# A change to a kernel

A Trainium2 kernel in raw Bass. Each change is traced through the code before it is run; then its result is given, and at the end why.

## The inputs

From the reference program:

~~~python
D_MODEL = 1024
BATCH = 1
SEQ = 512
DEPTH = 1
MLA_HEADS = 8
MLA_NOPE = 64
MLA_ROPE = 32
MLA_V = 64
MLA_QK = MLA_NOPE + MLA_ROPE
MLA_Q_RANK = 384
MLA_KV_RANK = 256
ROPE_THETA = 10000.0
NSA_HEADS = 8
NSA_KV_HEADS = 2
NSA_GROUP = NSA_HEADS // NSA_KV_HEADS
NSA_HEAD_DIM = 64
N_BRANCH = 3
CMP_BLOCK = 32
CMP_STRIDE = 16
CMP_HIDDEN = 128
SEL_BLOCK = 64
SEL_TOP_N = 16
WINDOW = 512
FORCE_SCORE = 1e4
REL_BUCKETS = 32
REL_MAX_DIST = 128
D_FF = 4 * D_MODEL
Q_BLOCK = 128
SEL_Q_BLOCK = 64
EPS = 1e-6
MLA_OUT = MLA_HEADS * MLA_V
NSA_OUT = NSA_HEADS * NSA_HEAD_DIM
MIX_WIDTH = MLA_OUT + NSA_OUT
IN_SPLIT_SIZES = (MLA_Q_RANK, MLA_KV_RANK, MLA_ROPE, NSA_HEADS * NSA_HEAD_DIM,
                  2 * N_BRANCH * NSA_KV_HEADS * NSA_HEAD_DIM, N_BRANCH * NSA_HEADS)
D_IN = sum(IN_SPLIT_SIZES)
kernel_name = "hymba_mla_nsa_hybrid_block"
_drawn_inputs = setup_inputs
def setup_inputs(seed: int = 0) -> dict:
    key = jax.random.key(seed)
    ks = jax.random.split(key, 21)
    L = DEPTH
    def nrm(k, shape, scale):
        return jax.random.normal(k, shape, jnp.float32) * scale
    def gain(k, shape):
        return 1.0 + 0.01 * jax.random.normal(k, shape, jnp.float32)
    return {
        "x": nrm(ks[0], (BATCH, SEQ, D_MODEL), 1.0),
        "ln1_g": gain(ks[1], (L, D_MODEL)),
        "w_in": nrm(ks[2], (L, D_MODEL, D_IN), D_MODEL ** -0.5),
        "mla_cq_norm_g": gain(ks[3], (L, MLA_Q_RANK)),
        "mla_ckv_norm_g": gain(ks[4], (L, MLA_KV_RANK)),
        "mla_w_uq": nrm(ks[5], (L, MLA_Q_RANK, MLA_HEADS * MLA_QK), MLA_Q_RANK ** -0.5),
        "mla_w_ukv": nrm(ks[6], (L, MLA_KV_RANK, MLA_HEADS * (MLA_NOPE + MLA_V)), MLA_KV_RANK ** -0.5),
        "mla_q_gain": gain(ks[7], (L, MLA_QK)),
        "mla_k_gain": gain(ks[8], (L, MLA_QK)),
        "nsa_q_gain": gain(ks[9], (L, NSA_HEAD_DIM)),
        "nsa_k_gain": gain(ks[10], (L, N_BRANCH, NSA_HEAD_DIM)),
        "nsa_cmp_pe": nrm(ks[11], (L, 2, CMP_BLOCK, NSA_HEAD_DIM), 0.1),
        "nsa_cmp_w1": nrm(ks[12], (L, 2, CMP_BLOCK * NSA_HEAD_DIM, CMP_HIDDEN), (CMP_BLOCK * NSA_HEAD_DIM) ** -0.5),
        "nsa_cmp_w2": nrm(ks[13], (L, 2, CMP_HIDDEN, NSA_HEAD_DIM), CMP_HIDDEN ** -0.5),
        "rel_bias": nrm(ks[14], (REL_BUCKETS, NSA_HEADS), 0.5),
        "grp_norm_mla": gain(ks[15], (L, MLA_OUT)),
        "grp_norm_nsa": gain(ks[16], (L, NSA_OUT)),
        "w_o": nrm(ks[17], (L, MIX_WIDTH, D_MODEL), MIX_WIDTH ** -0.5),
        "ln2_g": gain(ks[18], (L, D_MODEL)),
        "w_up": nrm(ks[19], (L, D_MODEL, D_FF), D_MODEL ** -0.5),
        "w_down": nrm(ks[20], (L, D_FF, D_MODEL), D_FF ** -0.5),
    }
def setup_inputs(seed=0):
    import zlib
    import numpy as np
    out = dict(_drawn_inputs(seed))
    spreads = {}
    factors = {'ln1_g': 4.749,
     'mla_cq_norm_g': 8.0,
     'mla_ckv_norm_g': 7.623,
     'mla_q_gain': 8.0,
     'mla_k_gain': 8.0,
     'nsa_q_gain': 8.0,
     'nsa_k_gain': 8.0,
     'grp_norm_mla': 8.0,
     'grp_norm_nsa': 8.0,
     'ln2_g': 7.643}
    for name, (base, spread) in spreads.items():
        noise = np.random.default_rng([zlib.crc32(name.encode()), seed]).standard_normal(out[name].shape)
        drawn = base * np.exp(spread * noise) if base else spread * noise
        out[name] = __import__('jax').numpy.asarray(drawn.astype(out[name].dtype))
    for name, factor in factors.items():
        out[name] = (out[name] * factor).astype(out[name].dtype)
    return out
~~~

## The kernel

This version passes the check below. Parts that the changes do not touch are left out, as marked.

~~~python
from contextlib import ExitStack
import concourse.bass as bass
import numpy as np
from concourse import mybir
F32 = mybir.dt.float32
F32R = mybir.dt.float32r
ALU = mybir.AluOpType
ACT = mybir.ActivationFunctionType
AX = mybir.AxisListType
P = 128
D_MODEL, SEQ, D_FF = 1024, 512, 4096
NT = SEQ // P
KD = D_MODEL // P
HEADS = 8
NOPE, ROPE, QK, VD = 64, 32, 96, 64
Q_RANK, KV_RANK = 384, 256
# ... lines 17 to 21 left out
EPS = 1e-6
# ... lines 23 to 33 left out
N_UP = D_FF // P
RAW, RING = 3, 5
STARTED = 4
PAIRS = (N_UP - STARTED) // 2
STEPS = N_UP // 4
# ... lines 39 to 50 left out
    def add(what, count, width, split=True, first=0):
        out.extend((what, i, width, split) for i in range(first, count))
# ... lines 53 to 75 left out
PIECES = weight_pieces()
PIECE_AT = {(what, i): n for n, (what, i, _, _) in enumerate(PIECES)}
X_AGAIN = PIECE_AT["w1", 3]
APART = PIECE_AT["up", 0]
SPLIT_AT = {n: m for m, n in enumerate(n for n, p in enumerate(PIECES) if p[3] and n != APART)}
SPLITS = list(SPLIT_AT)
N_WEIGHTS = PIECE_AT["P", 0]
G_AT = ["G3", "G4", "G1", "G7"]
COPIES = {}
SP_COPIES = list(range(9, 25))
# ... lines 86 to 92 stand in the diff
TAP = CMP_STRIDE + SEQ + CMP_STRIDE
NEAR = 640
# ... lines 95 to 101 left out
    def mark(self, key=0):
        self.count += self.step
        self.known[self.name, key] = self.count
        return self.sem, self.step
    def at(self, key=0):
        return self.sem, self.known.get((self.name, key), self.step)
UNITS = [("mla", t, h) for t in range(NT) for h in range(HEADS)]
# ... lines 109 to 150 left out
def last_user(piece):
    what, i, _, _ = PIECES[piece]
# ... lines 153 to 204 left out
for _kind, _ in OUTS:
# ... lines 206 to 219 left out
def build(nc, a, out, known):
    with ExitStack() as ctx:
        base = (nc.sbuf_base + 63) // 64 * 64
        top = [base]
        def place(name, cols, dt=F32, at=None, parts=P):
            off = top[0] if at is None else at
            if at is None:
                top[0] += cols * 4
            assert off + cols * 4 <= nc.sbuf_usable_end, (name, off)
            return nc.alloc_sbuf_tensor_at(name, [parts, cols], dt, offset=off)[:, :]
        def psum(name):
            return ctx.enter_context(nc.psum_tensor(name, [P, 512], F32))[:, :]
        def signal(name, step=1):
            return Signal(nc, ctx, name, known, step)
        x_pad = place("x", NT * (D_MODEL + 4)).rearrange("p (t d) -> p t d", t=NT)
        x, x_eps, x_square = x_pad[:, :, 0:D_MODEL], x_pad[:, :, D_MODEL:D_MODEL + 1], x_pad[:, :, 0:D_MODEL + 1]
        raw = place("raw", RAW * 1024).rearrange("p (s n) -> p s n", s=RAW)
        w_hi = place("w_hi", RING * 1024, F32R).rearrange("p (s n) -> p s n", s=RING)
        w_lo = place("w_lo", RING * 1024, F32R).rearrange("p (s n) -> p s n", s=RING)
        act_hi = place("act_hi", KD * SEQ, F32R).rearrange("p (k s) -> p k s", k=KD)
# ... lines 240 to 245 left out
        r_nk = top[0]
# ... lines 247 to 271 left out
        c_row = place("c_row", NT * (Q_RANK + KV_RANK), at=r_mla + 4096).rearrange("p (t n) -> p t n", t=NT)
# ... lines 273 to 277 left out
        c_lo = place("c_lo", 5 * SEQ, F32R, at=r_bias + 5 * SEQ * 4).rearrange("p (k s) -> p k s", k=5)
        x_later = place("x_t", (NT - 1) * D_MODEL, at=r_work).rearrange("p (t k s) -> p t k s", t=NT - 1, k=KD)
# ... lines 280 to 285 stand in the diff
        qk_out = place("qk_out", HEADS * QK, at=base + 6144)
        qk_sq = place("qk_sq", HEADS * QK, at=base + 9216)
# ... lines 288 to 323 left out
        g_tmp = [place(f"g_tmp{e}", 512, at=at).rearrange("p (k s) -> p k s", k=4)
# ... lines 325 to 327 left out
        def halves_of(n):
            if n == APART:
                return apart_hi, apart_lo
            m = SPLIT_AT[n] % RING
            return w_hi[:, m, :], w_lo[:, m, :]
        def quads(tile, width=4):
            return tile.rearrange("p (c n) -> p c n", c=width)
        def job_halves(d):
# ... lines 336 to 338 left out
            k, cols = ((0, 0), (4, 2 * P), (0, 2 * P))[d - RING]
# ... lines 340 to 350 left out
        def rows_factor(g):
            if g in G_AT:
                return g_all[:, G_AT.index(g), 0, :, :], g_all[:, G_AT.index(g), 1, :, :]
# ... lines 354 to 360 stand in the diff
            return n_q[:, :, (2 + half) * P:(3 + half) * P]
        def pair_slots(p):
# ... lines 363 to 386 left out
        ss_ln, rs_ln = stat(NT), stat(NT)
# ... lines 388 to 394 left out
        neg_rs, gain1 = stat(NT), stat(KD)
        banks = [psum(f"bank{i}") for i in range(8)]
# ... lines 397 to 403 stand in the diff
        consts_in, gainc_in, gain1_in = signal("consts_in", 16), signal("gainc_in", 16), signal("gain1_in", 16)
        onehot_in, vec_out = signal("onehot_in", 16), signal("vec_out", 16)
# ... lines 406 to 409 left out
        hi_done, lo_done = signal("hi_done"), signal("lo_done")
        piece_used, taps_used = signal("piece_used"), signal("taps_used")
        dense_done, turned = signal("dense_done"), signal("turned")
        scores, mixed = signal("scores"), signal("mixed")
        pair_hi, pair_lo = signal("pair_hi"), signal("pair_lo")
        squares, copied, turn_hi = signal("squares"), signal("copied"), signal("turn_hi")
# ... lines 416 to 418 left out
        summed, scaled, turn_lo = signal("summed"), signal("scaled"), signal("turn_lo")
        lows, dve_pt, o_used = signal("lows"), signal("dve_pt"), signal("o_used")
        mixed_last = signal("mixed_last")
        dve_step, x2_done, sq_done, factor_lo = signal("dve_step"), signal("x2_done"), signal("sq_done"), signal("factor_lo")
        part_in, factor_diff, job_used = signal("part_in"), signal("factor_diff"), signal("job_used")
        rows_kept, g_kept, g_sum, g_hi, g_lo, uv_done = signal("rows_kept"), signal("g_kept"), signal("g_sum"), signal("g_hi"), signal("g_lo"), signal("uv_done")
        weight_diff, pair_kept, pair_out, pair_relu = signal("weight_diff"), signal("pair_kept"), signal("pair_out"), signal("pair_relu")
        y_done = signal("y_done")
        rsqrt_done, pool_step, roped = signal("rsqrt_done"), signal("pool_step"), signal("roped")
        mix_done = signal("mix_done")
        vec_dram = nc.dram_tensor("bias_by_distance", [HEADS, VEC], F32, kind="Internal").ap()
        sums_dram = nc.dram_tensor("down_sums", [len(SUM_JOBS), P, 1024], F32, kind="Internal").ap()
# ... lines 431 to 436 left out
        def raw_free(n):
            what, i, _, split = PIECES[n]
# ... lines 439 to 447 left out
        def used_by(n):
            what, i, _, _ = PIECES[n]
# ... lines 450 to 472 left out
        def pair_banks(p):
            x_, z_ = (D, S)[p % 2]
            return x_, z_, T[p % 2][:, 0:2 * P]
        def latent_bank(t):
            return (S + O)[t]
# ... lines 478 to 500 left out
        def copy_quadrants(engine, kind, k):
            if kind == "up":
                engine.dma_start(up_sums[k], a["w_pairs"][k // 2, 0]).then_inc(*up_copied[k // BATCH].mark(k))
# ... lines 504 to 521 stand in the diff
                    sp.wait_ge(*raw_free(n - RAW))
                if what == "quad" and n + 1 - RAW >= PIECE_AT["quad", (0, 0)]:
                    j = PIECES[n - RAW]
                    if j[0] == "quad":
                        sp.wait_ge(*dve_step.at(("w_diff", j[1][1])))
                if what == "sum" and PIECES[n - RAW][0] == "quad":
                    sp.wait_ge(*dve_step.at(("w_diff", PIECES[n - RAW][1][1])))
                if what == "sum":
                    k = SUM_JOBS.index(i)
                    sp.wait_ge(*sum_added[k % 4].at(k))
                    source = sums_dram[k]
                elif what in ("A", "B"):
                    k = 2 * i + int(what == "B")
                    sp.wait_ge(*up_added[k // BATCH].at(BATCH * (k // BATCH) + BATCH - 1))
# ... lines 536 to 542 stand in the diff
                if n == X_AGAIN:
                    sp.wait_ge(*turned.at(("orow", "mla", NT - 1)))
                    for t in range(2):
                        sp.dma_start(x[:, t, :], a["x"][t * P:(t + 1) * P, :]).then_inc(*x_back.mark(t))
                if n == PIECE_AT["wo", 5]:
                    sp.wait_ge(*mixed.at(LAST_OF[OUTS.index(("win", 3))]))
                    for t in range(2, NT):
                        sp.dma_start(x[:, t, :], a["x"][t * P:(t + 1) * P, :]).then_inc(*x_rest.mark(t))
                if n == 4:
                    sp.dma_start(gain_c, a["gain_c"]).then_inc(*gainc_in.mark())
                if n == 6:
                    sp.dma_start(consts[:, P:CONST_LOADED], a["consts"][:, P:]).then_inc(*consts_in.mark())
# ... lines 555 to 563 left out
            sp.wait_ge(*y_out.at(Y_ORDER[-1]))
        @block.gpsimd
        def _(pool):
            pool.memset(half_neg, -0.5).then_inc(*pool_step.mark("half"))
            pool.memset(x_eps, (D_MODEL * EPS) ** 0.5).then_inc(*pool_step.mark("eps"))
# ... lines 569 to 571 left out
            def rsqrt(key, out_, in_, width, after=None):
                pool.tensor_scalar(in_, in_, 1.0 / width, EPS, ALU.mult, ALU.add).then_inc(*pool_step.mark(("ms", key)))
                pool.wait_ge(*pool_step.at(("ms", key)))
                n = in_.shape[1]
# ... lines 576 to 582 stand in the diff
            pool.dma_start(onehot, a["onehot"]).then_inc(*onehot_in.mark("table"))
            def latent_rsqrt(b, t):
                c, width = (t, Q_RANK) if b == "cq" else (NT + t, KV_RANK)
                pool.wait_ge(*squares.at((b, t)))
# ... lines 587 to 590 left out
            pool.tensor_scalar(const("g_q"), const("g_q"), -float(QK) ** -0.5, 1.0, ALU.mult, ALU.mult).then_inc(*pool_step.mark("gq"))
            pool.tensor_scalar(const("g_nq"), const("g_nq"), -float(HD) ** -0.5, 1.0, ALU.mult, ALU.mult).then_inc(*pool_step.mark("gnq"))
# ... lines 593 to 699 left out
                pool.tensor_tensor(rs_ln[:, t:t + 1], ss_ln[:, t:t + 1], half_neg[:, 0:1], ALU.pow).then_inc(*rsqrt_done.mark(("ln2", t)))
# ... lines 701 to 712 left out
            for p in range(PAIRS):
                pool.wait_ge(*dense_done.at(("A", p)))
                add_half(2 * p)
                pool.wait_ge(*dense_done.at(("B", p)))
                add_half(2 * p + 1)
            for h in range(2 * PAIRS, 2 * len(SUM_JOBS)):
                pool.wait_ge(*job_free(1 + (h - 2 * PAIRS) * 5 // 4))
# ... lines 720 to 731 stand in the diff
                    act.wait_ge(*used_by(SPLITS[SPLIT_AT[n] - RING]))
                if PIECES[n][0] == "wo":
                    act.wait_ge(*consts_in.at())
                    for j, gain in enumerate(group_gains(n)):
                        ins = act.activation(hi[:, 512 * j:512 * j + 512], raw[:, n % RAW, 512 * j:512 * j + 512], ACT.Copy, scale=gain)
                elif PIECES[n][0] in IN_BLOCKS:
                    if n == 0:
# ... lines 739 to 744 stand in the diff
                else:
                    ins = act.activation(hi[:, 0:width], raw[:, n % RAW, 0:width], ACT.Copy)
                ins.then_inc(*hi_done.mark(n))
            def after(group):
                for n in SPLIT_AFTER.get(group, ()):
                    split_hi(n)
            def to_hi(key, dst, cols, width):
# ... lines 752 to 755 left out
                act.activation(dst, src, ACT.Copy).then_inc(*turn_hi.mark(key))
            def ln1_square(t):
                act.wait_ge(*x_in[t].at())
# ... lines 759 to 795 stand in the diff
                act.wait_ge(*dense_done.at(key))
                act.wait_ge(*squares.at(("ckv", t - 1) if t else ("cq", NT - 1)))
                act.activation(square[:, KV_RANK:KV_RANK + ROPE], bank[:, KV_RANK:KV_RANK + ROPE], ACT.Square, scale=rs, accum_out=ss_kr[:, t:t + 1]).then_inc(*squares.mark(("kr", t)))
                act.activation(square[:, 0:KV_RANK], bank[:, 0:KV_RANK], ACT.Square, scale=rs, accum_out=ss_c[:, NT + t:NT + t + 1]).then_inc(*squares.mark(key))
                act.activation(kr[:, t, :], bank[:, KV_RANK:KV_RANK + ROPE], ACT.Copy, scale=rs).then_inc(*copied.mark(("kr", t)))
                act.activation(c_row[:, t, Q_RANK:], bank[:, 0:KV_RANK], ACT.Copy, scale=rs).then_inc(*copied.mark(key))
# ... lines 802 to 812 stand in the diff
            split_hi(SPLITS[10])
            latent_hi("cq", 2)
# ... lines 815 to 911 left out
            def pair_his(n):
                if n in PAIR_KEYS:
                    t = PAIR_KEYS[n]
                    cols = slice(t * P, (t + 1) * P)
# ... lines 916 to 959 left out
            def ln_his(t, halves=range(2)):
                for half in halves:
                    to_hi(("ln2", t, half), act_hi[:, 4 * half:4 * half + 4, t * P:(t + 1) * P], 4, P)
# ... lines 963 to 1010 left out
            def factor_hi_of(g, a):
                act.wait_ge(*g_sum.at((g, a)))
                if g == "G6":
                    act.wait_ge(*dense_done.at(("up", STARTED - 1)))
                act.activation(rows_factor(g)[0][:, :, a * P:(a + 1) * P], g_part(g, a), ACT.Copy).then_inc(*g_hi.mark((g, a)))
# ... lines 1016 to 1025 left out
            def keep(p):
                if p >= 2:
                    act.wait_ge(*pair_out.at(("diagonal", p - 2)))
                act.wait_ge(*dense_done.at(("A", p)))
                act.activation(pair_sum(p), pair_banks(p)[1].rearrange("p (h s) -> p h s", h=2), ACT.Copy).then_inc(*pair_kept.mark(p))
# ... lines 1031 to 1033 left out
            def diagonal_square(p):
                act.wait_ge(*pair_out.at(("diagonal", p)))
                squared(("diagonal", p), diagonal(p), -1.0)
# ... lines 1037 to 1051 stand in the diff
                act.wait_ge(*dense_done.at(key))
                act.activation(a_all[:, f, :], up_bank(f), ACT.Relu).then_inc(*relu_done.mark(f))
                act.wait_ge(*relu_done.at(f))
# ... lines 1055 to 1098 left out
        def _(dve):
            def split_lo(n):
                width, (hi, lo) = PIECES[n][2], halves_of(n)
                dve.wait_ge(*hi_done.at((n, 0) if PIECES[n][0] in IN_BLOCKS else n))
                if PIECES[n][0] == "wo":
                    for j, gain in enumerate(group_gains(n)):
                        cols = slice(512 * j, 512 * j + 512)
                        ins = dve.scalar_tensor_tensor(lo[:, cols], raw[:, n % RAW, cols], gain,
                                                       hi[:, cols].bitcast(F32), ALU.mult, ALU.subtract)
                elif PIECES[n][0] in IN_BLOCKS:
# ... lines 1109 to 1114 stand in the diff
                else:
                    ins = dve.tensor_tensor(lo[:, 0:width], raw[:, n % RAW, 0:width],
                                            hi[:, 0:width].bitcast(F32), ALU.subtract)
                ins.then_inc(*lo_done.mark(n))
            def after(group):
                for n in SPLIT_AFTER.get(group, ()):
                    split_lo(n)
            def to_lo(key, dst, hi, cols):
                dve.wait_ge(*turn_hi.at(key))
                src = TD[bank_of("T", key)][:, 0:cols * P].rearrange("p (k s) -> p k s", k=cols)
# ... lines 1125 to 1135 stand in the diff
                    dve.wait_ge(*turned.at(("ln2", t + 2, 1)))
                ins = dve.scalar_tensor_tensor(ln2_row[:, t % 2, cols], x[:, t, cols], rs_ln[:, t:t + 1], gain_ln2[:, cols], ALU.mult, ALU.mult)
                if cols.stop == D_MODEL:
                    ins.then_inc(*scaled.mark(("ln2", t)))
            def ln_lows(t, name, halves=range(2)):
                for half in halves:
                    if name == "ln2" and t >= 2:
                        dve.wait_ge(*rows_kept.at((t, half)))
                    to_lo((name, t, half), act_lo[:, 4 * half:4 * half + 4, t * P:(t + 1) * P],
                          act_hi[:, 4 * half:4 * half + 4, t * P:(t + 1) * P], 4)
# ... lines 1146 to 1160 stand in the diff
                dve.tensor_copy(bias_vec[:, lo:hi], TD[bank_of("T", ("vec", j))][32 * j:32 * j + 8, 0:hi - lo]).then_inc(*dve_step.mark(f"vec{j}"))
# ... lines 1162 to 1179 stand in the diff
            latent_lo("cq", 1)
            for j in range(4):
# ... lines 1182 to 1189 left out
            def head_sums(name, t):
                n = QK if name == "uq" else NOPE
                dve.wait_ge(*squares.at((name, t, 1)))
# ... lines 1193 to 1357 left out
            def pair_los(n):
                if n - 1 in PAIR_KEYS:
                    t = PAIR_KEYS[n - 1]
                    cols = slice(t * P, (t + 1) * P)
# ... lines 1362 to 1368 left out
                if n - 1 in PAIR_QUERIES:
                    t = PAIR_QUERIES[n - 1]
                    dst = q_pairs[t % 2]
                    cols = slice(t * P, (t + 1) * P)
# ... lines 1373 to 1516 left out
            dve.wait_ge(*rsqrt_done.at(("mix", 1, 0)))
            dve.wait_ge(*turned.at(("mix", 1, 2)))
            dve.tensor_scalar(mix_row[:, 1, :], o_nsa[:, 0, :], rs_mix[:, NT:NT + 1], None, ALU.mult).then_inc(*mixed_last.mark())
            def factor_sum(g, a):
# ... lines 1521 to 1528 stand in the diff
                    ins = dve.tensor_tensor(dst, late(0), late(1), ALU.subtract)
                elif g == "G4":
                    dve.tensor_copy(dst, early(0)).then_inc(*g_kept.mark(a))
                    dve.wait_ge(*g_kept.at(a))
                    ins = dve.tensor_tensor(dst, early(1), dst, ALU.subtract)
                elif g == "G6":
                    ins = dve.scalar_tensor_tensor(dst, early(0), -1.0, late(0), ALU.mult, ALU.subtract)
                else:
                    ins = dve.scalar_tensor_tensor(dst, early(1), -1.0, late(1), ALU.mult, ALU.subtract)
                ins.then_inc(*g_sum.mark((g, a)))
            def factor_low(g, a):
                hi, lo = (h[:, :, a * P:(a + 1) * P] for h in rows_factor(g))
                dve.wait_ge(*g_hi.at((g, a)))
                dve.tensor_tensor(lo, g_part(g, a), hi.bitcast(F32), ALU.subtract).then_inc(*g_lo.mark((g, a)))
# ... lines 1543 to 1554 left out
            def cross_out(p):
                x_, _, _ = pair_banks(p)
                dve.wait_ge(*pair_kept.at(p))
                dve.tensor_tensor(cross(p), halves(x_)[:, ::-1, :], pair_sum(p), ALU.add).then_inc(*pair_out.mark(("cross", p)))
            def first_out(p):
                w_ = pair_banks(p)[2]
                z = pair_sum(p)
                dve.wait_ge(*dense_done.at(("D", p)))
# ... lines 1563 to 1565 left out
            def diagonal_out(p):
                x_, _, _ = pair_banks(p)
                dve.wait_ge(*dense_done.at(("B", p)))
                dve.wait_ge(*pair_out.at(("first", p)))
                dve.tensor_tensor(diagonal(p), halves(x_), pair_sum(p), ALU.add).then_inc(*pair_out.mark(("diagonal", p)))
            def row_diffs(i):
# ... lines 1572 to 1601 stand in the diff
            after(("up", 2))
            diff_lo(1)
            after(("up", 3))
            def weight_difference(i):
                for q in (0, 3):
                    n = PIECE_AT["quad", (q, i)]
                    dve.wait_ge(*raw_in[n % RAW].at(n))
                if i:
                    dve.wait_ge(*lo_done.at(("m1", i - 1)))
                else:
                    dve.wait_ge(*dense_done.at(("D", PAIRS - 2)))
                n = PIECE_AT["quad", (0, i)]
                dve.tensor_tensor(w_diff, quads(raw[:, n % RAW, :]), quads(raw[:, (n + 1) % RAW, :]), ALU.subtract).then_inc(*dve_step.mark(("w_diff", i)))
# ... lines 1615 to 1721 left out
        def _(pe):
# ... lines 1723 to 1737 left out
            def piece(what, i):
                n = PIECE_AT[what, i]
                pe.wait_ge(*lo_done.at(n))
                return halves_of(n)
# ... lines 1742 to 1774 left out
            def expand(name, t, c):
# ... lines 1776 to 1785 left out
                ins.then_inc(*dense_done.mark(key))
            def turn_heads(name, t):
                pe.wait_ge(*roped.at((name, t)))
                for half in range(2):
                    turn((name, t, half), [qk_out[:, (4 * half + h) * QK:(4 * half + h + 1) * QK] for h in range(4)],
                         (copied, ("turned", (name, t, half))))
# ... lines 1792 to 1803 stand in the diff
                    ins.then_inc(*dense_done.mark((name, t)))
                elif t == NT - 1:
# ... lines 1806 to 1818 left out
            for n in (512, 512, 256):
                pe.matmul(latent_bank(NT - 1)[:, 0:n], warm[:, 0:P], warm[:, 0:n], start=True, stop=True)
# ... lines 1821 to 1828 stand in the diff
                for t in range(NT):
                    latent_part("ckv", i, t)
# ... lines 1831 to 1836 left out
            def query_part(i, t):
                if i == 0:
                    pe.wait_ge(*copied.at(("ckv", t)))
# ... lines 1840 to 1921 left out
            def mix_pair(n):
                kind, t, _ = UNITS[n]
# ... lines 1924 to 1992 left out
            def project_out(g, t, c, j):
                key = ("wo", g, t, c)
                if j == 0:
                    take("D", key, (x2_done, (g, t, c)))
                    pe.wait_ge(*turn_lo.at(("mix", g, t)))
# ... lines 1998 to 2003 left out
                                (h[:, k * 512:(k + 1) * 512], l[:, k * 512:(k + 1) * 512]), j == 0 and k == 0, j == 1 and k == 1)
                if j:
# ... lines 2006 to 2011 stand in the diff
                for k in ks:
                    ws = slice(k * P, (k + 1) * P)
                    pe.matmul(dst, h[:, ws], act_hi[:, k, cols], start=k == 0, stop=False)
                    pe.matmul(dst, h[:, ws], act_lo[:, k, cols], start=False, stop=False)
                    ins = pe.matmul(dst, l[:, ws], act_hi[:, k, cols], start=False, stop=k == KD - 1)
                return ins
            last = len(UNITS)
            for n in range(last + 10):
# ... lines 2020 to 2048 left out
                    project_out(*job)
                for t in (3, 2):
                    if n - N_MLA == LN2_AT[t][2]:
# ... lines 2052 to 2074 stand in the diff
                for k in range(KD // 2):
                    pe.matmul(dst, h[:, k * P:(k + 1) * P], g_h[:, k, :], start=start and k == 0, stop=False, skip_group_check=onto)
                    pe.matmul(dst, h[:, k * P:(k + 1) * P], g_l[:, k, :], start=False, stop=False, skip_group_check=onto)
                    ins = pe.matmul(dst, l[:, k * P:(k + 1) * P], g_h[:, k, :], start=False, stop=k == KD // 2 - 1, skip_group_check=onto)
# ... lines 2079 to 2101 stand in the diff
                    pe.wait_ge(*g_sum.at(("G6", 0)))
                pe.wait_ge(*lo_done.at(("d", p)))
                pair_product(w_, d_halves[p % 2], "G1").then_inc(*dense_done.mark(("D", p)))
            def last_products(p):
                x_ = pair_banks(p)[0]
                if p == 0:
                    pe.wait_ge(*g_lo.at(("G7", 0)))
                    pe.wait_ge(*g_lo.at(("G6", 0)))
# ... lines 2110 to 2112 left out
                pair_product(x_[:, 0:2 * P], (h[:, 512:1024], l[:, 512:1024]), "G7", start=False, onto=True).then_inc(*dense_done.mark(("B", p)))
            def job(d):
# ... lines 2115 to 2120 left out
                closes, onto = i == STEPS - 1, m in ("m6", "m7")
                for t in range(2):
# ... lines 2123 to 2150 left out
                                    (h[:, ws, :], l[:, ws, :]), opens and j == 0, closes and j == 1, onto)
                    if i == STEPS - 1:
# ... lines 2153 to 2159 stand in the diff
                    own_products(p + 1)
                else:
# ... lines 2162 to 2174 left out
    half = ROPE // 2
# ... lines 2176 to 2184 left out
    return np.eye(P, dtype=np.float32), mask, rope.reshape(P, -1), onehot
def kernel(**inputs):
# ... lines 2187 to 2192 left out
    weights = np.zeros((N_WEIGHTS, P, 1024), np.float32)
    for n, (what, i, width, _) in enumerate(PIECES[:N_WEIGHTS]):
        if what in IN_BLOCKS:
            block = np.concatenate([w_in[:, lo:lo + m] for lo, m in IN_BLOCKS[what]], axis=1)
            part = chunks(block[2 * i * P:2 * (i + 1) * P])
        elif what in ("uq", "ukv"):
            part = v["mla_w_" + what][0][i * P:(i + 1) * P]
        elif what == "w1":
            part = chunks(v["nsa_cmp_w1"][0, i // 2, 8 * P * (i % 2):8 * P * (i % 2 + 1)])
        elif what == "wo":
            k, c = 4 * (i // 4) + 2 * (i % 2), i // 2 % 2
            part = chunks(w_o[k * P:(k + 2) * P, 512 * c:512 * (c + 1)])
        else:
            part = chunks(w_up[:, i * P:(i + 1) * P])
        weights[n, :, 0:width] = part.reshape(P, width)
    up = w_up.reshape(2, KD // 2, P, N_UP, P).transpose(3, 2, 0, 1, 4)[STARTED:].reshape(PAIRS, 2, P, 2, 512)
# ... lines 2209 to 2219 left out
    x_t = v["x"][0].reshape(NT, P, KD, P).transpose(0, 3, 2, 1).reshape(NT, P, D_MODEL)
# ... lines 2221 to 2227 left out
    for _ in range(2):
        nc = bacc.Bacc("TRN2", target_bir_lowering=False, num_devices=1)
        ins = {k: nc.dram_tensor(k, x.shape, mybir.dt.from_np(x.dtype), kind="ExternalInput").ap() for k, x in arrays.items()}
# ... lines 2231 to 2234 left out
~~~

## The check

Each version is built for the chip and then run in the instruction-level simulator with its race detector on. The run must end, and the outputs must be finite and agree with the reference within bounds. A version can fail by a data race, a semaphore race, a deadlock, NaN or inf, wrong values, a read of memory that it has not written, or a refusal by the build. The simulator fills memory that was never written with NaN and refuses most reads of bytes that still belong to an earlier tile.

## Change 1, to the kernel above

~~~diff
--- before.py
+++ after.py
@@ -86,7 +86,8 @@
 COPIES_ALL = [("up", k) for k in range(2 * PAIRS)] + [("down", k) for k in range(len(SUM_JOBS))]
 for _n, _copy in zip(SP_COPIES, COPIES_ALL):
     COPIES.setdefault(_n, []).append(_copy)
-TURNED_AT = {0: [(0, 0)], 2: [(1, 0), (2, 0), (3, 0)], 3: [(0, 1)], 4: [(1, 1), (2, 1), (3, 1)]}
+X_PARTS = {t: [(0, 2), (2, 4), (4, 8)] if t == 0 else [(0, 4), (4, 8)] for t in range(NT)}
+TURNED_AT = {0: [(0, 0)], 1: [(0, 1)], 2: [(1, 0), (2, 0), (3, 0)], 3: [(0, 2)], 4: [(1, 1), (2, 1), (3, 1)]}
 ROWS_AT = {4: (0, 1), 5: (2, 3)}
 UNIT_COPIES = {2 * _i: _copy for _i, _copy in enumerate(COPIES_ALL[len(SP_COPIES):])}
 Y_ORDER = [(0, 1), (1, 1), (2, 0), (3, 0), (2, 1), (3, 1), (0, 0), (1, 0)]
@@ -280,6 +281,7 @@
         x_first = place("x_first", D_MODEL, at=r_mk + 24576).rearrange("p (k s) -> p k s", k=KD)
         x_t = [x_first] + [x_later[:, t, :, :] for t in range(NT - 1)]
         ln_sq = place("ln_sq", D_MODEL + 1, at=r_mk + 16384)
+        ln_sq_v = place("ln_sq_v", D_MODEL, at=r_nk)
         ln2_row = place("ln2_row", 2 * D_MODEL, at=r_mk).rearrange("p (b n) -> p b n", b=2)
         ln2_sq = place("ln2_sq", D_MODEL + 1, at=r_mk + 8192)
         qk_row = place("qk_row", 2 * HEADS * QK, at=base).rearrange("p (b n) -> p b n", b=2)
@@ -354,7 +356,7 @@
             k, cols = {"B11": (0, 0), "B22": (4, 2 * P), "G6": (0, 2 * P)}[g]
             return act_hi[:, k:k + 4, cols:cols + 2 * P], act_lo[:, k:k + 4, cols:cols + 2 * P]
         def g_part(g, a):
-            return g_tmp[{"G1": 0, "G4": 1, "G7": 2, "G3": 3, "G6": 5 - a}[g]]
+            return g_tmp[{"G1": 0, "G4": 1, "G7": 2, "G3": 5 - 2 * a, "G6": 5 - a}[g]]
         def kept_rows(t, half):
             if t == NT - 1:
                 return bias[:, 0:4, half * P:(half + 1) * P]
@@ -397,7 +399,8 @@
         D, T, S, O = banks[0:2], banks[2:4], banks[4:6], banks[6:8]
         TD = T + D
         x_in = [signal(f"x_in{t}", 16) for t in range(NT)]
-        xt_in = [[signal(f"xt_in{t}{half}", 16) for half in range(2)] for t in range(NT)]
+        xt_in = [[signal(f"xt_in{t}{part}", 16) for part in range(len(X_PARTS[t]))] for t in range(NT)]
+        first_half_in = signal("first_half_in", 16)
         x_back, x_rest = signal("x_back", 16), signal("x_rest", 16)
         raw_in = [signal(f"raw_in{s}", 16) for s in range(RAW)]
         ident_in = signal("ident_in", 16)
@@ -504,18 +507,17 @@
             else:
                 m, step = SUM_JOBS[k]
                 engine.dma_start(sums_dram[k], a["w_down"][SUMS[m][0], step]).then_inc(*sum_copied[k // 8].mark(k))
-        first_piece_in = raw_in[0].mark(0)
         block = ctx.enter_context(nc.Block())
         @block.sync
         def _(sp):
             def load_x(t):
                 sp.dma_start(x[:, t, :], a["x"][t * P:(t + 1) * P, :]).then_inc(*x_in[t].mark())
-            def load_turned(t, half):
-                ks = slice(4 * half, 4 * half + 4)
-                sp.dma_start(x_t[t][:, ks, :], a["x_t"][t].rearrange("p (k s) -> p k s", k=KD)[:, ks, :]).then_inc(*xt_in[t][half].mark())
+            def load_turned(t, part):
+                ks = slice(*X_PARTS[t][part])
+                sp.dma_start(x_t[t][:, ks, :], a["x_t"][t].rearrange("p (k s) -> p k s", k=KD)[:, ks, :]).then_inc(*xt_in[t][part].mark())
             for n, (what, i, width, split) in enumerate(PIECES):
-                for t, half in TURNED_AT.get(n, ()):
-                    load_turned(t, half)
+                for t, part in TURNED_AT.get(n, ()):
+                    load_turned(t, part)
                 for t in ROWS_AT.get(n, ()):
                     load_x(t)
                 if n >= RAW:
@@ -536,7 +538,11 @@
                     source = up_sums[k]
                 else:
                     source = a["w_pairs"][i, 0] if what == "P" else a["w_down"][i[0], i[1]] if what == "quad" else a["weights"][n, :, 0:width]
-                if n:
+                if n == 0:
+                    half = width // 2
+                    sp.dma_start(raw[:, 0, 0:half], source[:, 0:half]).then_inc(*first_half_in.mark())
+                    sp.dma_start(raw[:, 0, half:width], source[:, half:width]).then_inc(*raw_in[0].mark(0))
+                else:
                     sp.dma_start(raw[:, n % RAW, 0:width], source).then_inc(*raw_in[n % RAW].mark(n))
                 for copy in COPIES.get(n, ()):
                     copy_quadrants(sp, *copy)
@@ -576,7 +582,7 @@
                 pool.tensor_tensor(out_, in_, half_neg[0:in_.shape[0], 0:n], ALU.pow).then_inc(*rsqrt_done.mark(key))
             pool.wait_ge(*pool_step.at("half"))
             for t in range(NT):
-                pool.wait_ge(*squares.at(("ln1", t)))
+                pool.wait_ge(*(dve_step if t % 2 else squares).at(("ln1", t)))
                 pool.tensor_tensor(rs_ln[:, t:t + 1], ss_ln[:, t:t + 1], half_neg[:, 0:1], ALU.pow).then_inc(*rsqrt_done.mark(("ln1", t)))
             pool.wait_ge(*rsqrt_done.at(("ln1", NT - 1)))
             pool.tensor_scalar(neg_rs, rs_ln, -1.0, 1.0, ALU.mult, ALU.mult).then_inc(*pool_step.mark("neg"))
@@ -720,12 +726,14 @@
                 add_half(h)
         @block.scalar
         def _(act):
-            act.dma_start(raw[:, 0, 0:PIECES[0][2]], a["weights"][0, :, 0:PIECES[0][2]]).then_inc(*first_piece_in)
             act.dma_start(gain1, a["ln1_g"]).then_inc(*gain1_in.mark())
             act.dma_start(ident, a["consts"][:, 0:P]).then_inc(*ident_in.mark())
             def split_hi(n):
                 width, hi = PIECES[n][2], halves_of(n)[0]
-                act.wait_ge(*raw_in[n % RAW].at(n))
+                if n == 0:
+                    act.wait_ge(*first_half_in.at())
+                else:
+                    act.wait_ge(*raw_in[n % RAW].at(n))
                 if n == APART:
                     act.wait_ge(*mix_done.at((0, NT - 1)))
                 elif SPLIT_AT[n] >= RING:
@@ -739,6 +747,8 @@
                         act.wait_ge(*gain1_in.at())
                     for j, gain in enumerate(norm_gains(n)):
                         cols = slice(j * width // 2, (j + 1) * width // 2)
+                        if n == 0 and j:
+                            act.wait_ge(*raw_in[0].at(0))
                         ins = act.activation(hi[:, cols], raw[:, n % RAW, cols], ACT.Copy, scale=gain)
                         if j == 0:
                             ins.then_inc(*hi_done.mark((n, 0)))
@@ -759,37 +769,34 @@
                 if t == 0:
                     act.wait_ge(*pool_step.at("eps"))
                 if t:
-                    act.wait_ge(*squares.at(("ln1", t - 1)))
+                    act.wait_ge(*squares.at(("ln1", 0)))
                 act.activation(ln_sq, x_square[:, t, :], ACT.Square, scale=D_MODEL ** -0.5, accum_out=ss_ln[:, t:t + 1]).then_inc(*squares.mark(("ln1", t)))
-            def ln1_hi(t, half):
-                act.wait_ge(*xt_in[t][half].at())
-                act.activation(act_hi[:, 4 * half:4 * half + 4, t * P:(t + 1) * P], x_t[t][:, 4 * half:4 * half + 4, :],
-                               ACT.Copy).then_inc(*turn_hi.mark(("ln1", t, half)))
+            def ln1_hi(t, part):
+                ks = slice(*X_PARTS[t][part])
+                act.wait_ge(*xt_in[t][part].at())
+                act.activation(act_hi[:, ks, t * P:(t + 1) * P], x_t[t][:, ks, :], ACT.Copy).then_inc(*turn_hi.mark(("ln1", t, part)))
             act.wait_ge(*pool_step.at("half"))
             act.activation(neg_rs, half_neg[:, 0:NT], ACT.Copy)
             ln1_hi(0, 0)
             split_hi(SPLITS[0])
+            ln1_hi(0, 1)
             split_hi(SPLITS[1])
             for t in range(1, NT):
                 ln1_hi(t, 0)
             split_hi(SPLITS[2])
-            ln1_hi(0, 1)
+            ln1_hi(0, 2)
             split_hi(SPLITS[3])
             for t in range(1, NT):
                 ln1_hi(t, 1)
             ln1_square(0)
-            ln1_square(1)
             split_hi(SPLITS[4])
-            ln1_square(2)
-            ln1_square(3)
-            def cq_out(t):
+            def cq_square(t):
                 key = ("cq", t)
                 act.wait_ge(*dense_done.at(key))
                 if t:
                     act.wait_ge(*squares.at(("cq", t - 1)))
                 act.wait_ge(*rsqrt_done.at(("ln1", t)))
                 act.activation(square[:, 0:Q_RANK], latent_bank(t)[:, 0:Q_RANK], ACT.Square, scale=rs_ln[:, t:t + 1], accum_out=ss_c[:, t:t + 1]).then_inc(*squares.mark(key))
-                act.activation(c_row[:, t, 0:Q_RANK], latent_bank(t)[:, 0:Q_RANK], ACT.Copy, scale=rs_ln[:, t:t + 1]).then_inc(*copied.mark(key))
             def ckv_out(t):
                 key = ("ckv", t)
                 bank, rs = latent_bank(t), rs_ln[:, t:t + 1]
@@ -802,11 +809,14 @@
             def latent_hi(name, t):
                 lo, n = (0, 3) if name == "cq" else (3, 2)
                 to_hi((name, t), c_hi[:, lo:lo + n, t * P:(t + 1) * P], n, P)
-            for m in (5, 6, 7):
+            cq_square(0)
+            ln1_square(2)
+            cq_square(1)
+            split_hi(SPLITS[5])
+            cq_square(2)
+            cq_square(3)
+            for m in (6, 7, 8):
                 split_hi(SPLITS[m])
-            for t in range(NT):
-                cq_out(t)
-            split_hi(SPLITS[8])
             split_hi(SPLITS[9])
             latent_hi("cq", 0)
             latent_hi("cq", 1)
@@ -1037,15 +1047,18 @@
             ln_his(1, [0])
             to_hi(("mix", 1, 0), act_hi[:, 4:8, 0:P], 4, P)
             ln_his(1, [1])
-            for g in ("G1", "G4", "G7"):
+            for g in ("G3", "G1", "G4"):
                 factor_hi_of(g, 1)
-            after(("wo", 1, 0, 0))
+            split_hi(PIECE_AT["up", 2])
+            factor_hi_of("G7", 1)
+            split_hi(PIECE_AT["up", 3])
             ln_square(0)
-            after(("wo", 1, 0, 1))
+            split_hi(PIECE_AT["P", 0])
+            factor_hi_of("G3", 0)
+            split_hi(PIECE_AT["A", 0])
+            ln_his(0)
             diff_hi(0)
-            ln_his(0)
-            factor_hi_of("G3", 1)
-            for g in ("G4", "G1", "G7", "G3"):
+            for g in ("G4", "G1", "G7"):
                 factor_hi_of(g, 0)
             for f in range(STARTED):
                 key = ("up", f)
@@ -1109,6 +1122,7 @@
                     for j, gain in enumerate(norm_gains(n)):
                         cols = slice(j * width // 2, (j + 1) * width // 2)
                         if j:
+                            ins.then_inc(*lo_done.mark((n, 0)))
                             dve.wait_ge(*hi_done.at(n))
                         ins = dve.scalar_tensor_tensor(lo[:, cols], raw[:, n % RAW, cols], gain,
                                                        hi[:, cols].bitcast(F32), ALU.mult, ALU.subtract)
@@ -1125,11 +1139,22 @@
                 if key[0] == "mix":
                     src = backwards(src)
                 dve.tensor_tensor(dst, src, hi.bitcast(F32), ALU.subtract).then_inc(*turn_lo.mark(key))
-            def ln1_low(t, half):
-                ks, cols = slice(4 * half, 4 * half + 4), slice(t * P, (t + 1) * P)
-                dve.wait_ge(*turn_hi.at(("ln1", t, half)))
+            def ln1_low(t, part):
+                ks, cols = slice(*X_PARTS[t][part]), slice(t * P, (t + 1) * P)
+                dve.wait_ge(*turn_hi.at(("ln1", t, part)))
                 dve.tensor_tensor(act_lo[:, ks, cols], x_t[t][:, ks, :], act_hi[:, ks, cols].bitcast(F32),
-                                  ALU.subtract).then_inc(*turn_lo.mark(("ln1", t, half)))
+                                  ALU.subtract).then_inc(*turn_lo.mark(("ln1", t, part)))
+            def row_square(t):
+                dve.wait_ge(*x_in[t].at())
+                if t == 3:
+                    dve.wait_ge(*dve_step.at(("ln1", 1)))
+                dve.tensor_tensor_reduce(ln_sq_v, x[:, t, :], x[:, t, :], 1.0 / D_MODEL, EPS, ALU.mult, ALU.add,
+                                         ss_ln[:, t:t + 1]).then_inc(*dve_step.mark(("ln1", t)))
+            def cq_copy(t):
+                dve.wait_ge(*dense_done.at(("cq", t)))
+                dve.wait_ge(*rsqrt_done.at(("ln1", t)))
+                dve.tensor_scalar(c_row[:, t, 0:Q_RANK], latent_bank(t)[:, 0:Q_RANK], rs_ln[:, t:t + 1], None,
+                                  ALU.mult).then_inc(*dve_step.mark(("cq_row", t)))
             def ln2_rows(t, cols=slice(0, D_MODEL)):
                 dve.wait_ge(*rsqrt_done.at(("ln2", t)))
                 if t + 2 < NT:
@@ -1146,15 +1171,23 @@
             dve.memset(warm, 1.0).then_inc(*dve_step.mark("warm"))
             ln1_low(0, 0)
             split_lo(SPLITS[0])
+            ln1_low(0, 1)
             split_lo(SPLITS[1])
             for t in range(1, NT):
                 ln1_low(t, 0)
             split_lo(SPLITS[2])
-            ln1_low(0, 1)
+            ln1_low(0, 2)
             split_lo(SPLITS[3])
             for t in range(1, NT):
                 ln1_low(t, 1)
+            row_square(1)
+            cq_copy(0)
             split_lo(SPLITS[4])
+            row_square(3)
+            cq_copy(1)
+            split_lo(SPLITS[5])
+            cq_copy(2)
+            cq_copy(3)
             def vec_out_of(j):
                 lo, hi = 512 * j, min(512 * (j + 1), VEC)
                 dve.wait_ge(*turned.at("vec"))
@@ -1162,18 +1195,20 @@
             def latent_row(name, t):
                 lo, hi, c = (0, Q_RANK, t) if name == "cq" else (Q_RANK, Q_RANK + KV_RANK, NT + t)
                 dve.wait_ge(*rsqrt_done.at((name, t)))
-                dve.wait_ge(*copied.at((name, t)))
+                dve.wait_ge(*(dve_step.at(("cq_row", t)) if name == "cq" else copied.at((name, t))))
                 dve.scalar_tensor_tensor(c_row[:, t, lo:hi], c_row[:, t, lo:hi], rs_c[:, c:c + 1], gain_c[:, lo:hi],
                                          ALU.mult, ALU.mult).then_inc(*scaled.mark((name, t)))
             def latent_lo(name, t):
                 lo, n = (0, 3) if name == "cq" else (3, 2)
                 at = (slice(None), slice(lo, lo + n), slice(t * P, (t + 1) * P))
                 to_lo((name, t), c_lo[at], c_hi[at], n)
-            for m in (5, 6, 7):
-                split_lo(SPLITS[m])
             dve.wait_ge(*gainc_in.at())
-            for t in range(NT):
-                latent_row("cq", t)
+            latent_row("cq", 0)
+            latent_row("cq", 1)
+            split_lo(SPLITS[6])
+            latent_row("cq", 2)
+            latent_row("cq", 3)
+            split_lo(SPLITS[7])
             split_lo(SPLITS[8])
             split_lo(SPLITS[9])
             latent_lo("cq", 0)
@@ -1521,8 +1556,10 @@
                 late = lambda half: kept_rows(a + 2, half)
                 early = lambda half: TD[bank_of("T", ("ln2", a, half))].rearrange("p (k s) -> p k s", k=4)
                 dst = g_part(g, a)
-                if a == 0 and g != "G6":
+                if a == 0 and g in ("G1", "G4", "G7"):
                     dve.wait_ge(*g_lo.at((g, 1)))
+                if (g, a) == ("G6", 0):
+                    dve.wait_ge(*g_lo.at(("G3", 0)))
                 if g == "G1":
                     ins = dve.tensor_tensor(dst, early(0), late(1), ALU.add)
                 elif g == "G3":
@@ -1572,30 +1609,31 @@
                 dve.wait_ge(*sq_done.at(("diagonal", 2 * i - 1) if i else STARTED - 1))
                 dve.tensor_tensor(quadrant((0, 1), i), quadrant((0, 0), i), quadrant((0, 1), i), ALU.subtract)
                 dve.tensor_tensor(quadrant((1, 0), i), quadrant((1, 0), i), quadrant((1, 1), i), ALU.subtract).then_inc(*uv_done.mark(i))
+            factor_sum("G3", 1)
             ln_lows(1, "ln2", [0])
             mix_lows(1, 0)
             ln_lows(1, "ln2", [1])
             for g in ("G1", "G4", "G7", "G6"):
                 factor_sum(g, 1)
+            split_lo(PIECE_AT["up", 2])
             residual(1, 0, 0)
-            after(("wo", 1, 0, 0))
             residual(1, 0, 1)
+            split_lo(PIECE_AT["up", 3])
+            factor_low("G3", 1)
+            factor_sum("G3", 0)
             ln2_rows(0)
-            after(("wo", 1, 0, 1))
+            split_lo(PIECE_AT["P", 0])
+            factor_low("G3", 0)
+            split_lo(PIECE_AT["A", 0])
+            ln_lows(0, "ln2")
+            for g in ("G4", "G1", "G7"):
+                factor_low(g, 1)
             diff_of(0)
             for g in ("G4", "G1", "G7"):
-                factor_low(g, 1)
+                factor_sum(g, 0)
             diff_lo(0)
-            ln_lows(0, "ln2")
-            factor_sum("G3", 1)
             for g in ("G4", "G1", "G7"):
-                factor_sum(g, 0)
-            factor_low("G3", 1)
-            factor_low("G4", 0)
-            factor_sum("G3", 0)
-            factor_low("G1", 0)
-            factor_low("G7", 0)
-            factor_low("G3", 0)
+                factor_low(g, 0)
             factor_sum("G6", 0)
             after(("up", 1))
             diff_of(1)
@@ -1792,12 +1830,15 @@
             def latent_part(name, i, t):
                 n = BLOCK_COLS[name]
                 dst = latent_bank(t)[:, 0:n]
-                pe.wait_ge(*turn_lo.at(("ln1", t, i // 2)))
+                pe.wait_ge(*turn_lo.at(("ln1", t, i // 2 if t else min(i, 2))))
                 if name == "ckv" and i == 0:
-                    pe.wait_ge(*copied.at(("cq", t)))
-                h, l = piece(name, i)
+                    pe.wait_ge(*squares.at(("cq", t)))
+                    pe.wait_ge(*dve_step.at(("cq_row", t)))
+                n_piece = PIECE_AT[name, i]
+                h, l = halves_of(n_piece)
                 for j in range(2):
                     k = 2 * i + j
+                    pe.wait_ge(*lo_done.at(n_piece if j else (n_piece, 0)))
                     ins = three(dst, (act_hi[:, k, t * P:(t + 1) * P], act_lo[:, k, t * P:(t + 1) * P]), n,
                                 (h[:, j * n:(j + 1) * n], l[:, j * n:(j + 1) * n]), k == 0, k == KD - 1)
                 if i == 3:
@@ -1821,8 +1862,8 @@
             for t in range(NT):
                 for i in range(2):
                     latent_part("cq", i, t)
-            for i in (2, 3):
-                for t in range(NT):
+            for t in range(NT):
+                for i in (2, 3):
                     latent_part("cq", i, t)
             pe.wait_ge(*ident_in.at())
             for i in range(4):
@@ -2006,6 +2047,7 @@
                     ins.then_inc(*dense_done.mark(key))
                 elif t == WO_LAST[g]:
                     used(ins, "wo", i)
+            late_rows, early_rows = slice(2 * P, SEQ), slice(0, 2 * P)
             def up(f, cols, ks=range(KD)):
                 dst = up_bank(f)[:, cols]
                 h, l = piece("up", f)
@@ -2052,23 +2094,18 @@
                         turn_ln("ln2", t, kind="D")
                 if n == last + 6:
                     pe.wait_ge(*turn_lo.at(("ln2", 2, 1)))
-                    up(0, slice(2 * P, SEQ))
-                    up(1, slice(2 * P, SEQ), range(KD // 2))
+                    up(0, late_rows)
+                    up(1, late_rows, range(KD // 2))
             turn_ln("ln2", 1)
             turn_mix(1, 0)
-            up(1, slice(2 * P, SEQ), range(KD // 2, KD))
+            up(1, late_rows, range(KD // 2, KD))
             for c in range(2):
                 for j in range(2):
                     project_out(1, 0, c, j)
-            pe.wait_ge(*turn_lo.at(("ln2", 1, 1)))
-            up(0, slice(P, 2 * P))
-            up(1, slice(P, 2 * P))
-            up(2, slice(P, SEQ))
+            up(2, late_rows)
+            up(3, late_rows, range(KD // 2))
             turn_ln("ln2", 0)
-            up(3, slice(P, SEQ))
-            pe.wait_ge(*turn_lo.at(("ln2", 0, 1)))
-            for f in range(STARTED):
-                up(f, slice(0, P)).then_inc(*dense_done.mark(("up", f)))
+            up(3, late_rows, range(KD // 2, KD))
             def pair_product(dst, w, g, start=True, onto=False):
                 g_h, g_l = rows_factor(g)
                 h, l = w
@@ -2079,23 +2116,32 @@
                 return ins
             def own_products(p):
                 x_ = pair_banks(p)[0]
-                if p == 0:
-                    for g in ("G3", "G4"):
-                        pe.wait_ge(*g_lo.at((g, 0)))
-                    pe.wait_ge(*x2_done.at((1, 0, 1)))
-                elif p == 1:
+                if p == 1:
                     pe.wait_ge(*relu_done.at(1))
                 else:
                     pe.wait_ge(*pair_out.at(("diagonal", p - 2)))
                 h, l = piece("P", p)
                 pair_product(x_[:, 0:2 * P], (h[:, 512:1024], l[:, 512:1024]), "G4")
                 pair_product(x_[:, 2 * P:4 * P], (h[:, 0:512], l[:, 0:512]), "G3", start=False, onto=True).then_inc(*dense_done.mark(("P", p)))
+            def first_own_products(late):
+                x_, z_, _ = pair_banks(0)
+                h, l = piece("P", 0)
+                if late:
+                    pe.wait_ge(*x2_done.at((1, 0, 1)))
+                    pe.wait_ge(*g_lo.at(("G3", 0)))
+                    pair_product(x_[:, 2 * P:4 * P], (h[:, 0:512], l[:, 0:512]), "G3")
+                    h, l = piece("A", 0)
+                    pair_product(z_[:, 0:2 * P], (h[:, 0:512], l[:, 0:512]), "B22")
+                else:
+                    pe.wait_ge(*g_lo.at(("G4", 0)))
+                    pair_product(x_[:, 0:2 * P], (h[:, 512:1024], l[:, 512:1024]), "G4", start=False, onto=True).then_inc(*dense_done.mark(("P", 0)))
             def sum_products(p):
                 _, z_, w_ = pair_banks(p)
                 if p >= 2:
                     pe.wait_ge(*pair_out.at(("first", p - 2)))
                 h, l = piece("A", p)
-                pair_product(z_[:, 0:2 * P], (h[:, 0:512], l[:, 0:512]), "B22")
+                if p:
+                    pair_product(z_[:, 0:2 * P], (h[:, 0:512], l[:, 0:512]), "B22")
                 pair_product(z_[:, 2 * P:4 * P], (h[:, 512:1024], l[:, 512:1024]), "B11").then_inc(*dense_done.mark(("A", p)))
                 if p == 0:
                     pe.wait_ge(*g_lo.at(("G1", 0)))
@@ -2153,7 +2199,12 @@
                         ins.then_inc(*mixed.mark((m, t)))
                     elif t == 1:
                         ins.then_inc(*job_used.mark(d))
-            own_products(0)
+            first_own_products(True)
+            for t in (1, 0):
+                pe.wait_ge(*turn_lo.at(("ln2", t, 1)))
+            for f in range(STARTED):
+                up(f, early_rows).then_inc(*dense_done.mark(("up", f)))
+            first_own_products(False)
             for p in range(PAIRS):
                 sum_products(p)
                 if p + 1 < PAIRS:
~~~

### Trace

1. Hunks in order.
- `X_PARTS`, `TURNED_AT`: row block 0 of turned x loads in three parts, the others in two.
- `ln_sq_v`: 4096 bytes at `r_nk`. `g_part`: G3 uses `g_tmp[3]` for a=1 and `g_tmp[5]` for a=0.
- `xt_in` has 3+2+2+2 = 9 signals, plus `first_half_in`. Piece 0 loads from SP in two halves.
- Pool takes the odd ln1 sums from `dve_step`.
- ACT: piece 0 waits by half, and `cq_square` replaces `cq_out`. The tail is reordered.
- DVE: `lo_done` gains key `(n, 0)`; `row_square` and `cq_copy` are new; the tail is reordered.
- PE: `latent_part` has new waits and loop order; `up` covers late rows then early rows; `first_own_products` is new.

2. Piece 0. `half = width // 2` = 384 for a width of 768, equal to the j=0 slice. ACT waits `first_half_in` before j=0 and `raw_in[0].at(0)` before j=1. DVE waits `hi_done` at `(n, 0)`, then at `n`, so each half of raw has landed. Each DMA has its own semaphore, 16 each. `raw_in[0].mark(0)` still comes before mark(3), so its value stays 16. The removed ACT DMA leaves no second writer.

3. Turned parts. For t=0, `min(i, 2)` gives parts 0, 1, 2, 2 for i=0..3, and k=2i, 2i+1 lies in (0,2), (2,4), (4,8), (4,8). For t>0, `i // 2` matches (0,4), (4,8). ACT and DVE both issue (0,0), (0,1), (1..3,0), (0,2), (1..3,1), so the counts on `turn_hi` and `turn_lo` stand in issue order. SP loads (0,1) at n=1 and (0,2) at n=3, ahead of the pieces ACT takes next.

4. `lo_done` by half. In `split_lo`, `ins.then_inc(*lo_done.mark((n, 0)))` attaches to the j=0 instruction; the last gets `mark(n)`. PE waits `(n_piece, 0)` for j=0 and `n_piece` for j=1. Both cq and ckv take the IN_BLOCKS arm, so the key exists.

5. Sums. Even t: Square with scale D^-0.5 plus the padded element gives sum/D + EPS. Odd t: scale `1.0 / D_MODEL`, seed `EPS`, mult then add, the same value. All operands are SBUF at the same partitions. The builder's argument order for this call is not printed. `ln_sq_v` is rewritten by t=3 only after `dve_step.at(("ln1", 1))`. Who else holds `r_nk` at that time is left out.

6. Does the interleaving deadlock? ACT: ln1 square 0, split 4, cq 0, ln1 square 2, cq 1, split 5, cq 2, cq 3. DVE: row 1, copy 0, split 4, row 3, copy 1, split 5, copies 2 and 3. Pool needs ln1 0 (ACT), 1 (DVE), 2 (ACT), 3 (DVE). ACT cq 1 needs rsqrt 1, hence row 1, first on DVE. DVE copy 1 needs rsqrt 1. Copy 2 needs rsqrt 2, hence ACT square 2, issued before ACT's split 5. ACT cq 3 needs row 3, issued before DVE's split 5. Split 5 reuses slot 0 after cq piece 0 is used, which PE reaches without any of these. No cycle.

7. Is `square` the same memory as `ln_sq`, now that ln1 square 2 follows cq 0 without waiting for it? Its place is left out, but the old code also had no wait between ln1 square 3 and `cq_out(0)`, which only needed rsqrt 0. An overlap would have raced already.

8. Bank handover. PE's ckv i=0 overwrites `latent_bank(t)` after both `squares.at(("cq", t))` and `dve_step.at(("cq_row", t))`, so both readers are covered. `latent_row` waits `cq_row` before rewriting `c_row` in place. The removed `copied` key for cq has no remaining printed reader.

9. ACT's `cq_square(t)` and DVE's `cq_copy(t)` both wait `dense_done` and `rsqrt_done`, and neither waits for the other, so they may read one PSUM bank together. The Trainium skill's PSUM page states that two engines reading one bank and quadrant at once raises `PSUM_COLLISION` on the chip, read against read included. The check is a simulator with a race detector. Two reads do not conflict as memory accesses, but whether the detector models bank collision between readers is not shown. This stays open as the largest data-race risk.

10. x rows 1 and 3 are now read by DVE, and `qk_row` later lies over row 1. ACT has passed rsqrt ("ln1", 1) and ("ln1", 3), which follow the DVE reads through `dve_step` and Pool, so later ACT writers are ordered.

11. Tail, split pieces. With RING 5 and order wo4..wo7, up1 (up0 apart), up2, up3, P0, A0, the slots fall free as up2←wo4, up3←wo5, P0←wo6, A0←wo7. PE runs all four `project_out(1, 0, c, j)` before `up(2, late_rows)`. The order inside `weight_pieces` is left out, but the old groups c=0 and c=1 fit it.

12. Tail deadlock. DVE sums G3, G1, G4, G7, G6 for a=1 before `split_lo` of up2; ACT's G3, G1, G4 precede its up2 split. DVE residuals come before `split_lo` up3, whose hi does not depend on `ln_square(0)`. `factor_sum("G3", 0)` precedes `ln2_rows(0)`. ACT passes `ln_square(0)`, P0, G3 0, A0, then `ln_his(0)`. PE reaches `turn_ln("ln2", 0)` after up2 and up3 lows, issued before `ln2_rows(0)`. `diff_of(0)` follows `ln_lows(0)`, and ACT's `diff_hi(0)` follows `ln_his(0)`. ACT's last G4, G1, G7 follow `factor_sum` on DVE. All waits point backwards.

13. `g_tmp[5]`: G6 a=0 overwrites G3 a=0 after `g_lo.at(("G3", 0))`, and that low follows `g_hi`, so both readers finished. Earlier tenants of `g_tmp[3]` and `g_tmp[5]` are left out; their writes move earlier, a residual risk.

14. `act_hi[:, 4:8, 0:P]` holds mix (1,0) until `project_out`. `ln_his(0)` waits for a turn that PE issues after those matmuls, and PE matmuls complete in order. G6 overwrites k 0..3 of the late columns only after `dense_done` up 3, after every late product.

15. PSUM bits. `first_own_products(True)` puts G3 in D[0] columns 256..511 with start, clearing the bank. G4 later goes to columns 0..255 with `start=False`; those bits are clear, so it overwrites. D[0] and D[1] were released by `x2_done.at((1, 0, 1))`. B22 opens in D[1] columns 0..255; B11's start later clears bits but keeps the finished data, as the same page states. In the up banks, late rows finish before early rows start: up(1) and up(3) each run k 0..3 then 4..7 in the same columns with no other start in their bank. `if p:` keeps B22 from running twice. Rows 0 and 1 are both awaited by `for t in (1, 0)` before early rows, and B11 comes later.

16. Weighing. Order, values and slots close on the printed lines. Open points are joint reading of the latent banks and unseen neighbours of `r_nk`, `g_tmp[3]` and `g_tmp[5]`. The riskiest new access is `cq_copy` beside `cq_square`; both are reads, and the next writer is closed by the pair of waits in `latent_part`. The forecast is a pass, with a data race as the main alternative.

Verdict before the run: it passes the check (chance of passing: 66 in 100).

### Result

The version failed with a data race.

~~~text
PsumBankConflict: PSUM bank conflict (core 0): Activation READ(bank4) and the earlier DVE READ(bank4) both use PSUM bank 4, partitions 0-31, and nothing orders them: the earlier instruction is DVE instruction #21 and engine Activation is only synchronized with DVE instructions through #15.
Prior Instruction I-2863 : DVE TensorScalarPtr wait:S[rsqrt_done]>=1 out=[dt.float32@c_row_77_set:[[2560, 128], [1, 384]]] in=[dt.float32@bank4_set:[[512, 128], [1, 384]], dt.float32@stats_72_set+4:[[384, 128], [1, 1]]] op0=AluOpType.mult reverse0=False op1=AluOpType.bypass reverse1=False apply_transpose=False is_tensor_scalar_addr=False is_scalar_tensor_tensor=False is_tensor_tensor_scan=False negate_second_output=False  update:S[dve_step]++1
Current Instruction I-1135 : ACT Activation wait:S[rsqrt_done]>=1 out=[dt.float32@square_67_set:[[512, 128], [1, 384]], dt.float32@stats_72_set+8:[[384, 128], [1, 1]]] in=[dt.float32@bank4_set:[[512, 128], [1, 384]], 0, dt.float32@stats_72_set+4:[[384, 128], [1, 1]], 0] func=ActivationFunctionType.Square  update:S[squares]++1
~~~

## Trying a fix

Step 9 found it: `cq_copy(0)`, DVE instruction #21, and `cq_square(0)` on Activation both read bank4, while Activation is synchronized with DVE only through #15. The repair can order each pair; making the copy wait leaves the sums that `latent_rsqrt` awaits first.

~~~diff
--- before.py
+++ after.py
@@ -1153,4 +1153,5 @@
             def cq_copy(t):
                 dve.wait_ge(*dense_done.at(("cq", t)))
+                dve.wait_ge(*squares.at(("cq", t)))
                 dve.wait_ge(*rsqrt_done.at(("ln1", t)))
                 dve.tensor_scalar(c_row[:, t, 0:Q_RANK], latent_bank(t)[:, 0:Q_RANK], rs_ln[:, t:t + 1], None,
~~~

Each copy now follows the square's completed read of its bank. `cq_square(1)` needs `row_square(1)`, ahead of every copy; `cq_square(3)` needs `row_square(3)`, behind only `cq_copy(0)`, and split 5 on ACT waits for no copy, so no cycle appears. PE already awaits both readers. The remaining risk is a hidden fault over `r_nk`, `g_tmp` or the reordered tail; a pass is more likely than not. Chance of passing: 72 in 100.

The patched version passed the check.

The run confirms that one wait in `cq_copy` orders each pair of reads and closes no cycle; the patched version was not run on a chip. It cures the fault and gives up the overlap of Square and copy on one bank; the DVE work behind each copy now also stands behind that Square. Its waits on `dense_done` and `rsqrt_done` are now implied. The forecast's "behind only `cq_copy(0)`" holds among the copies: `row_square(1)` and `split_lo(SPLITS[4])` also precede `row_square(3)`.

## Why change 1 failed

The deciding rule is in the message and in the Trainium skill's PSUM page: two engines on one bank and quadrant need an order, reads included. In the passing kernel `cq_out` issued both the Square and the Copy on ACT, so only one engine read the bank there. The page measured overlapping ScalarE and VectorE reads mostly returning wrong data, so on a chip an overlap of these two raises the error and can give wrong data.

The trace in hindsight. Step 9 found the exact pair, both shared waits and the rule. It then held that "Two reads do not conflict as memory accesses" and left open whether the detector models bank collisions. Step 16 turned that open point into a pass with "both are reads". The check's own list does not name bank conflicts; the result shows that an unordered pair of reads by two engines on one bank and quadrant counts as a data race. With no wait of `cq_copy(t)` on `squares`, and none of `cq_square(t)` on `cq_row`, the unordered pair was visible before the run.

Step 8 holds but orders only the next writer, PE; it says nothing of the two readers against each other. Step 7 closes the overlap of `square` and `ln_sq` by inference from the old code, not by a placement or a wait. The patched version leaves the lines behind the residual doubts about `r_nk`, `g_tmp[3]` and `g_tmp[5]` unchanged, and it passed.

To carry over. When two engines access one PSUM bank and quadrant, reads included, look for waits that order the two accesses, directly or through other engines; a shared producer wait and a later writer that waits for both do not order them.
